# A change to a kernel

A Trainium2 kernel in Tile. Each change is traced through the code before it is run; then its result is given, and at the end why.

## The inputs

From the reference program:

~~~python
D_MODEL = 1024
BATCH = 1
SEQ = 512
DEPTH = 2
GRID_W = 64
CTX_LEN = 256
D_MIX = D_MODEL
D_RWKV = D_MIX // 4
RWKV_HEAD_DIM = 64
RWKV_HEADS = D_RWKV // RWKV_HEAD_DIM
DECAY_LORA = 64
ICL_LORA = 64
D_CONV = D_MIX // 4
CONV_WIDTH = 3
D_ATTN = D_MIX // 2
DIFF_HEAD_DIM = 64
DIFF_V_DIM = 2 * DIFF_HEAD_DIM
DIFF_HEADS = D_ATTN // DIFF_V_DIM
Q_BLOCK = 128
ROPE_THETA = 10000.0
ROPE_AXIS_DIM = DIFF_HEAD_DIM // 2
NORM_EPS = 1e-6
RWKV_GN_EPS = 64e-5
IN_SPLITS = (D_RWKV, D_RWKV, D_RWKV, DECAY_LORA, DECAY_LORA, ICL_LORA, ICL_LORA, D_RWKV,
             D_CONV, D_CONV, D_CONV, D_CONV,
             D_ATTN, D_ATTN, D_ATTN, D_ATTN)
D_IN = 4 * D_RWKV + 2 * DECAY_LORA + 2 * ICL_LORA + 4 * D_CONV + 4 * D_ATTN
CHUNK = 64
N_LEFT_CHUNKS = 8
BAND = (N_LEFT_CHUNKS + 1) * CHUNK
HEAD_DIM = 64
N_HEADS_A = 8
N_HEADS_B = 8
A_W = N_HEADS_A * HEAD_DIM
B_W = N_HEADS_B * HEAD_DIM
MIX_W = A_W + B_W
REL_CLIP = 256
LRU_WIDTH = D_MODEL
LRU_BLOCKS = 4
CONV_WIDTH_2 = 4
def setup_inputs(seed=0):
    out = dict(first_inputs(seed))
    for name, value in second_inputs(seed + 1).items():
        if name != "x":
            out[name + "_2"] = value
    return out
def setup_inputs(seed=0):
    import zlib
    import numpy as np
    out = dict(_drawn_inputs(seed))
    spreads = {}
    factors = {'rwkv_w_up': 5.761,
     'rwkv_ln_g': 3.906,
     'rwkv_ln_b': 30.235,
     'diff_subln_g': 2.734,
     'rg_b_a_2': 58.555,
     'rg_b_i_2': 27.394}
    for name, (base, spread) in spreads.items():
        noise = np.random.default_rng([zlib.crc32(name.encode()), seed]).standard_normal(out[name].shape)
        drawn = base * np.exp(spread * noise) if base else spread * noise
        out[name] = __import__('jax').numpy.asarray(drawn.astype(out[name].dtype))
    for name, factor in factors.items():
        out[name] = (out[name] * factor).astype(out[name].dtype)
    return out
~~~

## The kernel

This version passes the check below. Parts that the changes do not touch are left out, as marked.

~~~python
import math
from contextlib import ExitStack
import numpy as np
import concourse.bass as bass
import concourse.tile as tile
from concourse import mybir
F32 = mybir.dt.float32
F32R = mybir.dt.float32r
I32 = mybir.dt.int32
AF = mybir.ActivationFunctionType
ALU = mybir.AluOpType
AX = mybir.AxisListType
PSUM = bass.MemoryType.PSUM
DRAM = bass.MemoryType.DRAM
P = 128
D = 1024
KC = 8
TL = 512
TC = 256
T = TL + TC
DEPTH = 2
# ... lines 22 to 27 stand in the diff
    return v.reshape(v.shape[:-1] + (v.shape[-1] // P, P))
class Pack:
    def __init__(self):
        self.parts, self.off, self.n = [], {}, 0
    def add(self, name, arr):
        arr = np.ascontiguousarray(np.asarray(arr, np.float32))
        assert arr.shape[0] == P and arr.ndim == 2, (name, arr.shape)
        self.off[name] = (self.n, arr.shape[1])
        self.parts.append(arr)
# ... lines 37 to 62 left out
    same = (i[:, None] // 64) == (i[None, :] // 64)
# ... lines 64 to 89 left out
def param_pack(a):
    k = Pack()
    for l in range(DEPTH):
# ... lines 93 to 103 left out
        for n in ("norm_mix_pre_2", "norm_mix_post_2", "norm_ffn_pre_2", "norm_ffn_post_2"):
# ... lines 105 to 111 left out
def _wt(w, nk=8):
    K, N = w.shape
    return np.ascontiguousarray(w.reshape(K // (P * nk), nk, P, N // P, P).transpose(3, 0, 2, 1, 4))
def prep(inputs):
    a = {k: np.asarray(v) for k, v in inputs.items()}
    o = {}
    o["xT"] = np.ascontiguousarray(a["x"][0].T.reshape(KC, P, TL).transpose(1, 0, 2))
    o["ctxT"] = np.ascontiguousarray(a["ctx"][0].T.reshape(KC, P, TC).transpose(1, 0, 2))
    o["cc"] = np.ascontiguousarray(np.stack([a["c"][0], a["c_ctx"]], -1).reshape(KC, P, 2).transpose(1, 0, 2))
    o["modw"] = np.ascontiguousarray(a["mod_w"].reshape(2, KC, P, 6, 512).transpose(0, 3, 2, 1, 4))
# ... lines 122 to 126 left out
    o["win2"] = _wt(np.concatenate([aw[:, 0:1024], aw[:, 1536:2560]], 1))[:, 0]
    vw = np.concatenate([aw[:, 1024:1536], aw[:, 2560:3072]], 1)
    o["wv2"] = np.ascontiguousarray(vw.reshape(2, 4, P, 4, 256).transpose(3, 0, 2, 1, 4))
# ... lines 130 to 132 left out
    o["wout2"] = _wt(a["attn_w_out_2"][0])[:, 0]
    o["rgin"] = _wt(a["rg_w_in_2"][0])[:, 0]
    g = np.stack([a["rg_w_a_2"][0], a["rg_w_i_2"][0]], 1)
    o["rgg"] = np.ascontiguousarray(g.reshape(4, 2, 2, P, 256).transpose(0, 3, 1, 2, 4))
    o["rgout"] = _wt(a["rg_w_out_2"][0])[:, 0]
    o["fg"] = np.stack([_wt(a["ffn_w_gate_2"][l])[:, 0] for l in range(2)])
    o["fu"] = np.stack([_wt(a["ffn_w_up_2"][l])[:, 0] for l in range(2)])
    o["fd"] = np.stack([np.ascontiguousarray(a["ffn_w_down_2"][l].reshape(NF, P, KC, P).transpose(2, 1, 0, 3)) for l in range(2)])
# ... lines 141 to 145 left out
def _offsets():
    z = lambda *s: np.zeros(s, np.float32)
    dummy = dict(norm_pre_g=z(2, D), norm_post_g=z(2, D), mod_b=z(2, 3 * D), rwkv_w0=z(2, 2, 256), rwkv_a0=z(2, 2, 256),
                 rwkv_k_k=z(2, 256), rwkv_k_a=z(2, 256), rwkv_ln_g=z(2, 256), rwkv_ln_b=z(2, 256), rwkv_r_k=z(2, 4, 64),
                 conv_w=z(2, 3, 256), diff_subln_g=z(2, P), diff_lambda=z(2, 4, 64), norm_mix_pre_2=z(2, D),
                 norm_mix_post_2=z(2, D), norm_ffn_pre_2=z(2, D), norm_ffn_post_2=z(2, D), rg_conv_w_2=z(1, 4, 1, D),
                 rg_conv_b_2=z(1, D), rg_lambda_2=z(1, D), rg_b_a_2=z(1, 4, 256), rg_b_i_2=z(1, 4, 256))
    return param_pack(dummy).off, const_pack().off, const_pack0().off
class Kern:
# ... lines 155 to 175 left out
    def t(self, pool, shape, tag, bufs=1, dt=F32):
        self.uid += 1
        return pool.tile(list(shape), dt, tag=tag, name=f"{tag}_{self.uid}", bufs=bufs)
    def setup(self):
        nc = self.nc
        self.cp = self.pool("const")
        n = sum(w for _, w in self.poff.values())
        self.par = self.t(self.cp, [P, n], "par")
        n = sum(w for _, w in self.c0off.values())
        self.con0 = self.t(self.cp, [P, n], "con0")
        self.cct = self.t(self.cp, [P, KC, 2], "cct")
# ... lines 187 to 198 left out
    def load_w(self, src, nk=8, ncol=P, gain=None):
        nc = self.nc
        raw = self.t(self.wp, [P, nk, ncol], "wraw", self.wb[0])
        nc.sync.dma_start(out=raw, in_=src)
        hi = self.t(self.wp, [P, nk, ncol], "whi", self.wb[1], F32R)
        lo = self.t(self.wp, [P, nk, ncol], "wlo", self.wb[1], F32R)
        nc.scalar.copy(out=hi, in_=raw)
        nc.vector.tensor_tensor(out=lo, in0=raw, in1=hi.bitcast(F32), op=ALU.subtract)
        return hi, lo
    def split(self, hi, lo, src):
        self.nc.scalar.copy(out=hi, in_=src)
        self.nc.vector.tensor_tensor(out=lo, in0=src, in1=hi.bitcast(F32), op=ALU.subtract)
    def gemm(self, ps, wl, mov, total=None):
        nc = self.nc
        tot = sum(nk for _, _, nk in wl)
        kc = 0
        for hi, lo, nk in wl:
            for k in range(nk):
                for (w, sel) in ((hi, 0), (hi, 1), (lo, 0)):
                    for pp, mv in zip(ps, mov):
                        nc.tensor.matmul(pp, lhsT=w[:, k, :], rhs=mv(kc)[sel], start=(kc == 0 and w is hi and sel == 0),
                                         stop=(kc == tot - 1 and w is lo))
                kc += 1
    def rsqrt_cols(self, pool, src, n, eps=None, floor=None):
        nc = self.nc
        T_ = lambda s, dt=F32: self.t(pool, [P, 24], "rq" + s, 2, dt)[:, 0:n]
        v, m, y = T_("v"), T_("m"), T_("y")
        if eps is not None:
            nc.vector.tensor_scalar(out=v, in0=src, scalar1=float(eps), scalar2=None, op0=ALU.add)
        else:
            nc.vector.tensor_scalar(out=v, in0=src, scalar1=float(floor), scalar2=None, op0=ALU.max)
        nc.vector.tensor_scalar(out=m.bitcast(I32), in0=v.bitcast(I32), scalar1=1, scalar2=None, op0=ALU.logical_shift_right)
        nc.vector.tensor_scalar(out=y.bitcast(I32), in0=m.bitcast(I32), scalar1=-1.0, scalar2=float(0x5F3759DF), op0=ALU.mult, op1=ALU.add)
        for _ in range(3):
            nc.vector.tensor_tensor(out=m, in0=y, in1=y, op=ALU.mult)
            nc.vector.scalar_tensor_tensor(out=m, in0=m, scalar=-0.5, in1=v, op0=ALU.mult, op1=ALU.mult)
            nc.vector.scalar_tensor_tensor(out=y, in0=m, scalar=1.5, in1=y, op0=ALU.add, op1=ALU.mult)
        return y
    def tok_sum(self, ps, sqs, n):
        nc = self.nc
        for b in range(n // P):
            for i, sq in enumerate(sqs):
                nc.tensor.matmul(ps[:, b:b + 1], lhsT=sq[:, b * P:b * P + P], rhs=self.c("ones")[:, 0:1], start=i == 0, stop=i == len(sqs) - 1)
    def bcast(self, pool, ps, cols, nb):
        nc = self.nc
        for b in range(nb):
            dg = self.t(pool, [P, P], "dg", 2)
            nc.vector.tensor_scalar(out=dg, in0=self.c("ident"), scalar1=cols[:, b:b + 1], scalar2=None, op0=ALU.mult)
            nc.tensor.matmul(ps[:, b * P:b * P + P], lhsT=self.c("ones"), rhs=dg, start=True, stop=True)
    def heads_bcast(self, pool, ps, cols):
# ... lines 249 to 292 left out
    def rw_keys(self, l, ks, st):
        nc, R, rp = self.nc, self.R, self.rp
        q = R["coef"]
        pt = self.t(self.pa, [P, 512], "ax", self.nax)
        for hp in range(2):
            sq = self.t(st, [P, T], "st", self.nst)
# ... lines 299 to 302 left out
        for hp in range(2):
            mm = [self.t(st, [P, T], "st", self.nst) for _ in range(2)]
# ... lines 305 to 321 left out
        ps = self.t(self.pa, [P, 8, 64], "ax", self.nax)
# ... lines 323 to 332 left out
    def rw_stage(self, l, d, st, with_y):
# ... lines 334 to 344 left out
        for j, src in ((0, "lw"), (1, "la")):
            ps = self.t(pa, [P, 512], "ax", self.nax)
            th = tmp()
# ... lines 348 to 353 left out
        th, ta = outs
# ... lines 355 to 367 left out
        nc.scalar.activation(pi, cu, AF.Exp, scale=-1.0)
# ... lines 369 to 440 left out
        W = self.t(rp, [P, 8, 64], "W", self.rb)
        ps = self.t(pa, [P, 8, 64], "tx", 1)
# ... lines 443 to 508 left out
    def rw_readout(self, l, tb, zsrc, pool, ax, put):
# ... lines 510 to 519 left out
        ps = ax()
        nc.tensor.matmul(ps, lhsT=self.c("cen"), rhs=yc, start=True, stop=True)
        nc.scalar.copy(out=yc, in_=ps)
        nc.scalar.activation(y1, ps, AF.Square, scale=0.125)
        pt = ax()
        for hp in range(2):
# ... lines 526 to 529 left out
        ps = ax()
# ... lines 531 to 536 left out
        for hp in range(2):
# ... lines 538 to 542 left out
        ps = ax()
        nc.tensor.matmul(ps, lhsT=self.c("bd"), rhs=bp, start=True, stop=True)
# ... lines 545 to 547 left out
        for hp in range(2):
            nc.sync.dma_start(out=k1[:, hp * 256:hp * 256 + 256], in_=zsrc[hp][:, col])
        nc.vector.scalar_tensor_tensor(out=yc, in0=yc, scalar=0.5, in1=k1, op0=ALU.mult, op1=ALU.mult)
        for hp in range(2):
# ... lines 552 to 555 left out
        nc.scalar.activation(sc, self.cct, AF.Tanh, scale=0.5)
# ... lines 557 to 563 left out
    def mod_block(self, l, nb):
        nc = self.nc
        ps = self.t(self.pm, [P, 512], "mm", self.nmm)
        for pcx in range(4):
            hi, lo = self.load_w(self.i["modw"][l, nb, :, pcx * 2:pcx * 2 + 2, :], nk=2, ncol=512)
# ... lines 569 to 574 left out
        pt = self.t(self.pm, [P, 4, 2], "mm", self.nmm)
# ... lines 576 to 579 left out
    def prenorm_mod(self, l, x, hp_):
        nc = self.nc
        hi = self.t(hp_, [P, KC, T], "hhi", 1, F32R)
        lo = self.t(hp_, [P, KC, T], "hlo", 1, F32R)
        grp = ((slice(0, 512), 0), (slice(512, 768), 1))
        tp = self.pool("pn", es=self.pes)
        pt = self.t(self.pm, [P, 512], "mm", self.nmm)
        sq = self.t(tp, [P, KC, T], "sq")
        for kc in range(KC):
            nc.scalar.activation(sq[:, kc, :], x[:, kc, :], AF.Square, scale=1.0 / 32)
        self.tok_sum(pt, [sq[:, kc, :] for kc in range(KC)], T)
        cols = self.rsqrt_cols(self.cp, pt[:, 0:6], 6, eps=EPS)
# ... lines 592 to 597 left out
        for kc in range(KC):
# ... lines 599 to 605 left out
    def proj(self, w, lat=True, ctx=True):
        hi, lo = self.h
        wh, wl = self.load_w(w)
        ps, mv = [], []
        out = [None, None]
        for g, (on, s) in enumerate(((lat, slice(0, 512)), (ctx, slice(512, 768)))):
# ... lines 612 to 618 left out
    def silu2(self, dst, ps, pool):
        nc = self.nc
        n = ps.shape[-1]
        th = self.t(pool, [P, 512], "sth", 1)[:, 0:n]
        nc.scalar.activation(th, ps, AF.Tanh, scale=0.5)
        nc.vector.scalar_tensor_tensor(out=dst, in0=th, scalar=1.0, in1=ps, op0=ALU.add, op1=ALU.mult)
    def layer(self, l):
        nc, tc = self.nc, self.tc
        last = l == DEPTH - 1
        W = self.i["win"][l]
# ... lines 629 to 639 left out
        with ExitStack() as es:
# ... lines 641 to 682 left out
            rput(R["la"], self.proj(W[7]))
            for n, base, cx in (("r", 0, ctxo), ("v", 4, True)):
                for hp in range(2):
                    s = ST()
                    rput(s, self.proj(W[base + hp], ctx=cx))
# ... lines 688 to 692 left out
            for hp in range(2):
                ps = self.proj(W[8 + hp], ctx=ctxo)
# ... lines 695 to 702 left out
            for j in range(2):
                pc_ = self.proj(W[12 + j], ctx=ctxo)
# ... lines 705 to 707 left out
                ph = self.proj(W[14 + j], ctx=ctxo)
# ... lines 709 to 716 left out
                pb = self.proj(W[10 + j], ctx=ctxo)
                for a, b, g in seqs:
                    nc.vector.scalar_tensor_tensor(out=y[:, a:b], in0=pb[g], scalar=0.5, in1=y[:, a:b], op0=ALU.mult, op1=ALU.mult)
                pz = self.proj(W[16 + j], ctx=ctxo)
# ... lines 721 to 726 left out
            for h in range(4):
                for base, nm in ((18, "q"), (22, "k")):
                    cx = ctxo or nm == "k"
                    ps = self.proj(W[base + h], ctx=cx)
# ... lines 731 to 742 left out
                ps = self.proj(W[30 + h], ctx=ctxo)
# ... lines 744 to 750 left out
            hi, lo = self.h
            for half in range(2):
                pcs = [self.load_w(self.i["wv"][l, half, p_], nk=4, ncol=256) for p_ in range(2)]
                for b in range(6):
                    ps = self.t(self.pm, [P, 512], "mm", self.nmm)[:, 0:256]
                    tk = slice(b * 128, b * 128 + 128)
                    for kc in range(8):
                        wh, wl = pcs[kc // 4]
                        k = kc % 4
                        nc.tensor.matmul(ps, lhsT=hi[:, kc, tk], rhs=wh[:, k, :], start=kc == 0, stop=False)
                        nc.tensor.matmul(ps, lhsT=hi[:, kc, tk], rhs=wl[:, k, :], start=False, stop=False)
                        nc.tensor.matmul(ps, lhsT=lo[:, kc, tk], rhs=wh[:, k, :], start=False, stop=kc == 7)
# ... lines 763 to 772 left out
    def attn_phase(self, l, es):
# ... lines 774 to 778 left out
        self.yh = [(self.t(yp, [P, T], f"yhi{c}", 1, F32R), self.t(yp, [P, T], f"ylo{c}", 1, F32R)) for c in range(8)]
        n = TL if last else T
        with ExitStack() as e2:
            p2 = self.pool("ps2", space=PSUM, es=e2)
            pa = self.pool("paa", space=PSUM, es=e2)
            self.pm, self.nmm = pa, 1
            ap = self.pool("at", es=e2)
            AXT = lambda: self.t(pa, [P, 512], "ax", 2)
# ... lines 787 to 794 left out
            nc.vector.tensor_tensor(out=nlam, in0=ex[:, 1:2], in1=ex[:, 0:1], op=ALU.subtract)
# ... lines 796 to 798 left out
            for tb in range(1 if last else 0, 3):
                self.rw_readout(l, tb, (D_["zr0"], D_["zr1"]), ap, AXT,
                                lambda hp, col, y: self.split(self.yh[hp][0][:, col], self.yh[hp][1][:, col], y))
            for c, nm in ((2, "yc0"), (3, "yc1")):
                y = self.t(ap, [P, T], "qkr", 2)
                nc.sync.dma_start(out=y[:, 0:n], in_=D_[nm][:, 0:n])
                self.split(self.yh[c][0][:, 0:n], self.yh[c][1][:, 0:n], y[:, 0:n])
            for h in range(4):
                qk = {}
                for nm in ("q", "k"):
# ... lines 809 to 811 left out
                    a, b = self.t(ap, [P, T], nm + "hi", 2, F32R), self.t(ap, [P, T], nm + "lo", 2, F32R)
                    if nm == "q":
                        nc.vector.tensor_scalar(out=raw[:, 0:m], in0=raw[:, 0:m], scalar1=0.125, scalar2=None, op0=ALU.mult)
                    self.split(a[:, 0:m], b[:, 0:m], raw[:, 0:m])
                    qk[nm] = (a, b)
# ... lines 817 to 819 left out
                vh, vl = self.t(ap, [P, 6, 128], "vhi", 2, F32R), self.t(ap, [P, 6, 128], "vlo", 2, F32R)
                self.split(vh, vl, vr)
# ... lines 822 to 825 left out
                for qp in range(2 if last else 3):
                    k0 = 0 if qp < 2 else 512
                    nk = T - k0
                    nb = nk // 128
# ... lines 830 to 834 left out
                    for qi in range(2):
                        q0 = qp * 256 + qi * 128
                        for j in range(2):
                            r = slice(j * 64, j * 64 + 64)
                            s = self.t(p2, [P, 1024], "s2", 2)[:, 0:nk]
                            for a, b in ((0, min(nk, 512)), (512, nk)):
                                if b <= a:
                                    continue
                                for i, (x, y) in enumerate(((0, 0), (0, 1), (1, 0))):
                                    nc.tensor.matmul(s[:, a:b], lhsT=qk["q"][x][r, q0:q0 + 128], rhs=qk["k"][y][r, k0 + a:k0 + b],
# ... lines 845 to 847 left out
                            nc.scalar.activation(e[:, 0:nk], s, AF.Exp, bias=mx[:, qi, j:j + 1], accum_out=sm[:, qi, j:j + 1])
                            pe[qi, j] = e
                    for qi in range(2):
                        rc = self.t(ap, [P, 1], "rc", 4)
                        nc.vector.reciprocal(out=rc, in_=sm[:, qi, 1:2])
                        nc.vector.scalar_tensor_tensor(out=rc, in0=rc, scalar=nlam, in1=sm[:, qi, 0:1], op0=ALU.mult, op1=ALU.mult)
                        nc.vector.reciprocal(out=rs0[:, qp * 2 + qi:qp * 2 + qi + 1], in_=sm[:, qi, 0:1])
                        A = self.t(ap, [P, T], "A", 2)
                        p0, p1 = pe[qi, 0][:, 0:nk], pe[qi, 1][:, 0:nk]
                        nc.vector.tensor_scalar(out=p1, in0=p1, scalar1=rc, scalar2=None, op0=ALU.mult)
                        nc.gpsimd.tensor_tensor(out=A[:, 0:nk], in0=p1, in1=p0, op=ALU.add)
                        for b0 in range(0, nb, 4):
                            b1 = min(nb, b0 + 4)
                            pt = AXT()
                            for b in range(b0, b1):
                                nc.tensor.transpose(pt[:, (b - b0) * 128:(b - b0) * 128 + 128], A[:, b * 128:b * 128 + 128], self.c("ident"))
                            p3 = pt[:, 0:(b1 - b0) * 128].rearrange("p (a b) -> p a b", b=128)
                            hi_ = ath[:, b0:b1, qi * 128:qi * 128 + 128]
                            nc.scalar.copy(out=hi_, in_=p3)
                            nc.vector.tensor_tensor(out=atl[:, b0:b1, qi * 128:qi * 128 + 128], in0=p3, in1=hi_.bitcast(F32), op=ALU.subtract)
                    po = self.t(pa, [P, 512], "po", 1)[:, 0:256]
                    vb0 = 6 - nb
                    for b in range(nb):
                        for i, (x, y) in enumerate(((vh, ath), (vh, atl), (vl, ath))):
                            nc.tensor.matmul(po, lhsT=x[:, vb0 + b, :], rhs=y[:, b, :], start=b == 0 and i == 0, stop=b == nb - 1 and i == 2)
                    cs = slice(qp * 256, qp * 256 + 256)
                    nc.scalar.activation(osq[:, cs], po, AF.Square, scale=128.0 ** -0.5)
                    nc.scalar.activation(osb[:, cs], po, AF.Copy, scale=sg)
                pv = self.t(pa, [P, 512], "po", 1)
                self.tok_sum(pv, [osq[:, 0:n]], n)
# ... lines 878 to 881 left out
                cols = self.rsqrt_cols(self.cp, v_, n // P, eps=EPS)
                nc.vector.tensor_tensor(out=cols, in0=cols, in1=r_, op=ALU.mult)
                nc.vector.tensor_tensor(out=osb[:, 0:n], in0=osb[:, 0:n], in1=z[:, 0:n], op=ALU.mult)
                for a in range(0, n, 512):
                    b = min(n, a + 512)
                    bc = AXT()
                    self.bcast(ap, bc, cols[:, a // P:b // P], (b - a) // P)
                    nc.vector.tensor_tensor(out=osb[:, a:b], in0=bc[:, 0:b - a], in1=osb[:, a:b], op=ALU.mult)
                self.split(self.yh[4 + h][0][:, 0:n], self.yh[4 + h][1][:, 0:n], osb[:, 0:n])
            if l == 0:
                for nb in range(4, 6):
                    self.mod_block(0, nb)
                for nb in range(6):
                    self.mod_block(1, nb)
    def post_gemm(self, pieces, mov, grp, x, y, gain, nh, np_):
        nc = self.nc
        n = x.shape[-1]
        acc = self.t(np_, [P, n], "acc")
        wide = [slice(0, 512)] + ([slice(512, n)] if n > 512 else [])
        def put(m, s, p_):
            nc.vector.tensor_copy(out=y[:, m, s], in_=p_)
            if m == 0:
                nc.scalar.activation(acc[:, s], p_, AF.Square, scale=1.0 / 32)
            else:
                sq = self.t(np_, [P, 512], "sq", 2)[:, 0:s.stop - s.start]
                nc.scalar.activation(sq, p_, AF.Square, scale=1.0 / 32)
                nc.gpsimd.tensor_tensor(out=acc[:, s], in0=acc[:, s], in1=sq, op=ALU.add)
        for m in range(KC - nh):
            wl = [self.load_w(ap, nk=nk) + (nk,) for ap, nk in pieces(m)]
            ps = [self.t(self.pm, [P, 512], "mm", self.nmm)[:, 0:s.stop - s.start] for s in wide]
# ... lines 912 to 946 stand in the diff
        last = l == DEPTH - 1
        n = TL if last else T
        self.xes = ExitStack()
        xpool = self.pool("x", side="right", es=self.xes)
        self.x = x = self.t(xpool, [P, KC, n], "x")
# ... lines 952 to 956 left out
        with ExitStack() as e2:
            self.pm = self.pool("pmo", space=PSUM, es=e2)
            self.nmm, self.nt = 4, ("nt", 1)
            op = self.pool("op", es=e2)
            gg = self.t(op, [P, KC, 2], "gg")
            nc.vector.tensor_tensor(out=gg, in0=self.mod[l][:, 16:24, :], in1=self.pc(f"norm_post_g{l}", 0, 8).unsqueeze(2).broadcast_to([P, KC, 2]), op=ALU.mult)
            y = self.t(op, [P, KC, n], "y")
            grp = [(slice(0, 256), 0), (slice(256, 512), 0)] + ([] if last else [(slice(512, 768), 1)])
            for _ in self.post_gemm(lambda m: [(self.i["wout"][l, m], 8)], lambda kc, s: (self.yh[kc][0][:, s], self.yh[kc][1][:, s]),
                                    grp, x, y, lambda m, g: gg[:, m, g:g + 1], 2, op):
                pass
    def prenorm_half(self, s, gname, l):
        nc = self.nc
        hi, lo = self.h
        for kc in range(KC):
            g = self.pc(f"{gname}{l}", kc)
            nc.scalar.activation(hi[:, kc, s], self.x[:, kc, s], AF.Copy, scale=g)
            nc.vector.scalar_tensor_tensor(out=lo[:, kc, s], in0=self.x[:, kc, s], scalar=g, in1=hi[:, kc, s].bitcast(F32), op0=ALU.mult, op1=ALU.subtract)
        b = s.start // P
        cols = self.sq_stats(self.x, s, self.np_)
        nc.vector.tensor_copy(out=self.rsc[:, b:b + 2], in_=cols)
        bc = self.t(self.pm, [P, 512], *self.nt)[:, 0:256]
        self.bcast(self.np_, bc, cols, 2)
        nc.scalar.copy(out=self.rsb[:, s], in_=bc)
    def new_h(self):
# ... lines 982 to 996 stand in the diff
            y = self.t(self.pool("yo", es=es), [P, KC, TL], "yout")
            if nxt is not None:
                self.new_h()
            for s, g in self.post_gemm(wpieces, mov, [(slice(0, 256), 0), (slice(256, 512), 0)], self.x, y,
                                       lambda m, g: self.pc(f"{gname}{l}", m), nh, self.np_):
                if nxt is not None:
                    self.prenorm_half(s, *nxt)
                elif self.out is not None:
                    self.nc.sync.dma_start(out=self.out[:, :, s], in_=self.x[:, :, s])
    def second_setup(self, es):
# ... lines 1007 to 1009 left out
        self.np_ = self.pool("nrm", es=es)
        self.hp_ = self.pool("h2", es=es)
    def attn2(self):
        nc = self.nc
        with ExitStack() as es:
            yp = self.pool("y2", es=es)
            yh = [(self.t(yp, [P, TL], f"yhi{c}", 1, F32R), self.t(yp, [P, TL], f"ylo{c}", 1, F32R)) for c in range(8)]
            with ExitStack() as e2:
                pa = self.pm = self.pool("pa2", space=PSUM, es=e2)
                self.nmm, self.nt = 2, ("ax", 6)
                AXT = lambda: self.t(pa, [P, 512], "ax", 6)
                ap = self.pool("a2", es=e2)
                self.new_h()
                for s in (slice(0, 256), slice(256, 512)):
                    self.prenorm_half(s, "norm_mix_pre_2", 0)
                hi, lo = self.h
                tri = self.t(ap, [P, 128], "tri", 1, F32R)
                m8 = self.t(ap, [P, 128], "m8", 1, F32R)
                nc.vector.tensor_scalar(out=m8, in0=self.c("ones"), scalar1=-8.0, scalar2=None, op0=ALU.mult)
                tr32 = self.t(ap, [P, 512], "w1", 3)[:, 0:128]
# ... lines 1030 to 1073 stand in the diff
                for hd in range(9):
                    hp, e = hd // 2, hd % 2
# ... lines 1076 to 1084 stand in the diff
                    if prev is not None:
                        hp, e = (hd - 1) // 2, (hd - 1) % 2
# ... lines 1087 to 1094 stand in the diff
        for b in range(4):
            q = slice(b * 128, 512)
            s = slice(self.OFF[b], self.OFF[b + 1])
            for i, (x, y) in enumerate(((vhi, ph), (vhi, pl), (vlo, ph))):
                self.nc.tensor.matmul(po[:, q], lhsT=x[:, b, c64], rhs=y[:, s], start=b == 0 and i == 0, stop=b == 3 and i == 2)
        return po
    def chunk_attn(self, ap, AXT, qk, hp, vhi, vlo, c64):
        nc = self.nc
        (qh, ql), (kh, kl) = qk
        hs = (slice(0, 64), slice(64, 128))
        bts, pth, ptl = [], [], []
        for e in range(2):
# ... lines 1107 to 1110 left out
            bts.append(bt)
            pth.append(self.t(ap, [P, 1280], "pth", 2, F32R))
            ptl.append(self.t(ap, [P, 1280], "ptl", 2, F32R))
        for qb in range(4):
            nk = (qb + 1) * 128
            q = slice(qb * 128, qb * 128 + 128)
            ss = []
            for e in range(2):
                h = hs[e]
                ps = AXT()
                for i, (x, y) in enumerate(((qh, kh), (qh, kl), (ql, kh))):
                    nc.tensor.matmul(ps[:, 0:nk], lhsT=x[h, q], rhs=y[h, 0:nk], start=i == 0, stop=i == 2)
                s = self.t(ap, [P, 512], "w1", 3)
                mx = self.t(ap, [P, 1], "mx", 4)
                nc.vector.tensor_tensor_reduce(out=s[:, 0:nk], in0=ps[:, 0:nk], in1=bts[e][:, 512 - nk:512], scale=1.0, scalar=-3e38, op0=ALU.add,
# ... lines 1126 to 1128 left out
                nc.scalar.activation(s[:, 0:nk], s[:, 0:nk], AF.Exp, scale=0.125, bias=mx, accum_out=sm)
                nc.vector.reciprocal(out=sm, in_=sm)
                nc.vector.tensor_scalar(out=s[:, 0:nk], in0=s[:, 0:nk], scalar1=sm, scalar2=None, op0=ALU.mult)
                ss.append(s)
            for e in range(2):
                pt = AXT()
                for b in range(qb + 1):
                    nc.tensor.transpose(pt[:, b * 128:b * 128 + 128], ss[e][:, b * 128:b * 128 + 128], self.c("ident"))
                for b in range(qb + 1):
                    o = self.OFF[b] + (qb - b) * 128
                    d = slice(o, o + 128)
                    nc.scalar.copy(out=pth[e][:, d], in_=pt[:, b * 128:b * 128 + 128])
                    nc.vector.tensor_tensor(out=ptl[e][:, d], in0=pt[:, b * 128:b * 128 + 128], in1=pth[e][:, d].bitcast(F32), op=ALU.subtract)
        return [self.av(AXT, vhi, vlo, c64, pth[e], ptl[e]) for e in range(2)]
# ... lines 1143 to 1145 left out
    def stick_front(self, ap, AXT, qk, e):
        nc = self.nc
        (qh, ql), (kh, kl) = qk
        h = slice(e * 64, e * 64 + 64)
        nh = self.t(ap, [P, 1280], "pth", 2, F32R)
        nl = self.t(ap, [P, 1280], "ptl", 2, F32R)
        b13, b2, b0 = AXT(), AXT(), AXT()
        zz = {3: b13[:, 384:512], 2: b2[:, 0:256], 1: b13[:, 0:384], 0: b0}
        for kb in (3, 2, 1, 0):
# ... lines 1155 to 1157 left out
            for i, (x, y) in enumerate(((kh, qh), (kh, ql), (kl, qh))):
                mm = nc.tensor.matmul(zp, lhsT=x[h, kb * 128:kb * 128 + 128], rhs=y[h, q], start=i == 0 and kb != 1, stop=i == 2,
                                      skip_group_check=kb in (1, 3))
                if i == 0 and kb == 3:
                    first = mm
                if i == 0 and kb == 1:
                    self.tc.add_manual_dep(mm.ins, first.ins.name, mybir.DependencyInfo(mybir.DependencyClass.NoSync, mybir.DependencyReason.DATA),
# ... lines 1165 to 1167 left out
            a = self.t(ap, [P, 512], "w1", 3)[:, 0:n]
            nc.vector.scalar_tensor_tensor(out=a, in0=t1, scalar=-16.0, in1=zp, op0=ALU.mult, op1=ALU.add)
            nc.scalar.activation(a, a, AF.Exp, scale=0.125)
# ... lines 1171 to 1174 left out
            self.split(nh[:, s], nl[:, s], t1)
        return zz, nh, nl
    def stick_back(self, ap, AXT, front, vhi, vlo, c64, tri, m8):
        nc = self.nc
        zz, nh, nl = front
        wh, wl = self.t(ap, [P, 1280], "wh", 1, F32R), self.t(ap, [P, 1280], "wl", 1, F32R)
        for kb in (3, 2, 1, 0):
# ... lines 1182 to 1184 left out
            for w, k2 in lst:
                for src in (nh, nl):
# ... lines 1187 to 1189 left out
            nc.scalar.activation(w, zp, AF.Exp, scale=0.125)
            self.keep(w)
            s = slice(self.OFF[kb], self.OFF[kb + 1])
            self.split(wh[:, s], wl[:, s], w)
        return self.av(AXT, vhi, vlo, c64, wh, wl)
    def ffn(self, l):
        nc = self.nc
        with ExitStack() as es:
# ... lines 1198 to 1217 stand in the diff
            pa = self.pool("pa3", space=PSUM, es=es)
            yp = self.pool("y3", es=es)
            yh = [(self.t(yp, [P, TL], f"yhi{c}", 1, F32R), self.t(yp, [P, TL], f"ylo{c}", 1, F32R)) for c in range(8)]
            with ExitStack() as e2:
                rp = self.pool("rg", es=e2)
                W = lambda tag, b=2: self.t(rp, [P, 512], tag, b)
# ... lines 1224 to 1227 left out
                nc.scalar.activation(sp, sp, AF.Exp, scale=-1.0)
                nc.scalar.activation(sp, sp, AF.Ln, bias=1.0)
                nc.vector.tensor_scalar(out=s2, in0=lam, scalar1=-1.0, scalar2=0.0, op0=ALU.mult, op1=ALU.max)
                nc.vector.tensor_tensor(out=sp, in0=sp, in1=s2, op=ALU.add)
                nc.vector.tensor_scalar(out=s2, in0=sp, scalar1=2.0, scalar2=None, op0=ALU.mult)
                m4 = self.t(rp, [P, 8], "m4")
                nc.vector.tensor_scalar(out=m4, in0=sp, scalar1=-4.0, scalar2=None, op0=ALU.mult)
# ... lines 1235 to 1247 stand in the diff
                        for k in range(3):
                            sft = 3 - k
                            nc.vector.scalar_tensor_tensor(out=xc[:, sft:], in0=xr[:, 0:512 - sft], scalar=cw(k), in1=xc[:, sft:], op0=ALU.mult, op1=ALU.add)
                        a, b = self.t(rp, [P, 512], "xch", 3, F32R), self.t(rp, [P, 512], "xcl", 3, F32R)
                        self.split(a, b, xc)
                        xcs.append(xc)
                        xhl.append((a, b))
                    gw = [self.load_w(self.i["rgg"][blk, :, gi], nk=2, ncol=256) for gi in range(2)]
                    for j in range(2):
                        c = blk * 2 + j
                        th = []
                        for gi in range(2):
                            ps = self.t(pa, [P, 512], "ax", 3)
                            wh, wl = gw[gi]
                            cs = slice(j * 128, j * 128 + 128)
                            for kc in range(2):
                                nc.tensor.matmul(ps, lhsT=wh[:, kc, cs], rhs=xhl[kc][0], start=kc == 0, stop=False)
                                nc.tensor.matmul(ps, lhsT=wh[:, kc, cs], rhs=xhl[kc][1], start=False, stop=False)
                                nc.tensor.matmul(ps, lhsT=wl[:, kc, cs], rhs=xhl[kc][0], start=False, stop=kc == 1)
                            t = W(f"g{gi}")
                            nc.scalar.activation(t, ps, AF.Tanh, scale=0.5, bias=hb[:, gi * 8 + c:gi * 8 + c + 1])
                            th.append(t)
                        s = W("s")
                        nc.scalar.activation(s, th[0], AF.Tanh, scale=s2[:, c:c + 1], bias=s2[:, c:c + 1])
                        q = W("q")
                        nc.scalar.activation(q, th[0], AF.Exp, scale=m4[:, c:c + 1], bias=m4[:, c:c + 1])
                        nc.vector.tensor_scalar(out=q, in0=q, scalar1=0.5, scalar2=0.5, op0=ALU.mult, op1=ALU.add)
                        t = th[0]
                        nc.vector.scalar_tensor_tensor(out=t, in0=s, scalar=1.0, in1=q, op0=ALU.add, op1=ALU.mult)
                        nc.vector.tensor_scalar(out=t, in0=t, scalar1=-1.0, scalar2=2.0, op0=ALU.mult, op1=ALU.add)
                        nc.vector.tensor_tensor(out=q, in0=q, in1=t, op=ALU.mult)
                        nc.scalar.activation(s, s, AF.Sqrt)
                        u = th[1]
                        nc.vector.scalar_tensor_tensor(out=u, in0=u, scalar=1.0, in1=xcs[j], op0=ALU.add, op1=ALU.mult)
                        nc.vector.tensor_tensor(out=s, in0=s, in1=q, op=ALU.mult)
                        nc.vector.tensor_tensor(out=u, in0=u, in1=s, op=ALU.mult)
# ... lines 1284 to 1292 stand in the diff
                        nc.scalar.activation(g, g, AF.Tanh, scale=math.sqrt(2.0 / math.pi))
# ... lines 1294 to 1300 stand in the diff
        K.setup()
        K.dp = K.pool("dram", space=DRAM)
        with ExitStack() as e1:
            K.wp, K.wb = K.pool("wts", es=e1), (3, 2)
            cp1 = K.pool("const1", es=e1)
            K.con = K.t(cp1, [P, sum(w for _, w in K.coff.values())], "con")
# ... lines 1307 to 1322 left out
def kernel(**inputs):
# ... lines 1324 to 1328 left out
    out = nc.dram_tensor("out_0_dram", (P, KC, TL), F32, kind="ExternalOutput").ap()
# ... lines 1330 to 1334 left out
~~~

## The check

Each version is built for the chip and then run in the instruction-level simulator with its race detector on. The run must end, and the outputs must be finite and agree with the reference within bounds. A version can fail by a data race, a semaphore race, a deadlock, NaN or inf, wrong values, a read of memory that it has not written, or a refusal by the build. The simulator fills memory that was never written with NaN and refuses most reads of bytes that still belong to an earlier tile. Tile gives a tile its slot at its first write; tiles of one tag take their slots in the order in which the code first writes them, while other ready work may be reordered; a deadlock over slots is found when the kernel is built. The race detector takes semaphore waits and drains, with what follows from them, as order. Queue order serves between TensorE's matmuls and transposes, except in the row-tile case below; on another engine it does not order a compute instruction's write after an earlier compute instruction's read, whatever the distance. It also counts as data races, when nothing orders them, two engines on one PSUM bank and 32-partition quadrant, reads included; two matmuls from different row tiles of one tiling mode into one bank and quadrant; and two Pool instructions in which different Q7 cores both read or both write the same 16 partitions, the cores being counted from each operand's start partition. A wait on an engine's compute instruction covers its earlier compute instructions. Most reads of SBUF or PSUM bytes last written under another tensor's name are refused, padding included.

## Change 1, to the kernel above

~~~diff
--- before.py
+++ after.py
@@ -22,6 +22,7 @@
 DFF = 2816
 NF = DFF // P
 EPS = 1e-6
+HALVES = (slice(0, 256), slice(256, 512))
 GN_EPS = 64e-5
 def _cols(v):
     v = np.asarray(v, np.float32)
@@ -912,35 +913,32 @@
             self.gemm(ps, wl, [lambda kc, s=s: mov(kc, s) for s in wide])
             for s, p_ in zip(wide, ps):
                 put(m, s, p_)
-        wls = [[self.load_w(ap, nk=nk) + (nk,) for ap, nk in pieces(m)] for m in range(KC - nh, KC)]
         for s, g in grp:
             for m in range(KC - nh, KC):
-                ps = self.t(self.pm, [P, 512], "mm", self.nmm)[:, 0:256]
-                self.gemm([ps], wls[m - KC + nh], [lambda kc: mov(kc, s)])
+                wl = [self.load_w(ap, nk=nk) + (nk,) for ap, nk in pieces(m)]
+                ps = self.t(self.pm, [P, 512], "mm", self.nmm)[:, 0:s.stop - s.start]
+                self.gemm([ps], wl, [lambda kc: mov(kc, s)])
                 put(m, s, ps)
         for s, g in grp:
+            nb = (s.stop - s.start) // P
             pt = self.t(self.pm, [P, 512], *self.nt)
-            self.tok_sum(pt, [acc[:, s]], 256)
-            cols = self.rsqrt_cols(self.cp, pt[:, 0:2], 2, eps=EPS)
-            bc = self.t(self.pm, [P, 512], *self.nt)[:, 0:256]
-            self.bcast(np_, bc, cols, 2)
+            self.tok_sum(pt, [acc[:, s]], nb * P)
+            cols = self.rsqrt_cols(self.cp, pt[:, 0:nb], nb, eps=EPS)
+            bc = self.t(self.pm, [P, 512], *self.nt)[:, 0:nb * P]
+            self.bcast(np_, bc, cols, nb)
             for m in range(KC):
                 nc.vector.scalar_tensor_tensor(out=y[:, m, s], in0=y[:, m, s], scalar=gain(m, g), in1=bc, op0=ALU.mult, op1=ALU.mult)
-                nc.vector.tensor_tensor(out=x[:, m, s], in0=x[:, m, s], in1=y[:, m, s], op=ALU.add)
+                nc.gpsimd.tensor_tensor(out=x[:, m, s], in0=x[:, m, s], in1=y[:, m, s], op=ALU.add)
             yield s, g
     def sq_stats(self, x, s, np_):
-        nc = self.nc
         n = s.stop - s.start
-        acc = self.t(np_, [P, n], "acc2", 1)
+        pt = self.t(self.pm, [P, 512], *self.nt)
+        sqs = []
         for kc in range(KC):
-            if kc == 0:
-                nc.scalar.activation(acc, x[:, kc, s], AF.Square, scale=1.0 / 32)
-            else:
-                sq = self.t(np_, [P, 512], "sq", 2)[:, 0:n]
-                nc.scalar.activation(sq, x[:, kc, s], AF.Square, scale=1.0 / 32)
-                nc.gpsimd.tensor_tensor(out=acc, in0=acc, in1=sq, op=ALU.add)
-        pt = self.t(self.pm, [P, 512], *self.nt)
-        self.tok_sum(pt, [acc], n)
+            sq = self.t(np_, [P, 256], "sq8", 4)[:, 0:n]
+            self.nc.scalar.activation(sq, x[:, kc, s], AF.Square, scale=1.0 / 32)
+            sqs.append(sq)
+        self.tok_sum(pt, sqs, n)
         return self.rsqrt_cols(self.cp, pt[:, 0:n // P], n // P, eps=EPS)
     def outproj_phase(self, l, es):
         nc = self.nc
@@ -982,15 +980,11 @@
         self.h = (self.t(self.hp_, [P, KC, TL], "hhi", 1, F32R), self.t(self.hp_, [P, KC, TL], "hlo", 1, F32R))
         self.rsb = self.t(self.np_, [P, TL], "rsb", 1)
         self.rsc = self.t(self.np_, [P, 4], "rsc", 2)
-    def proj2(self, w):
-        return self.proj2m([w], False)[0]
-    def proj2m(self, ws, halves=True):
+    def proj2(self, w, s=slice(0, 512)):
         hi, lo = self.h
-        wl = [self.load_w(w) for w in ws]
-        ps = [self.t(self.pm, [P, 512], "mm", self.nmm) for _ in ws]
-        for s in ((slice(0, 256), slice(256, 512)) if halves else (slice(0, 512),)):
-            for p_, (wh, wl_) in zip(ps, wl):
-                self.gemm([p_[:, s]], [(wh, wl_, 8)], [lambda kc: (hi[:, kc, s], lo[:, kc, s])])
+        wh, wl = self.load_w(w)
+        ps = self.t(self.pm, [P, 512], "mm", self.nmm)[:, 0:s.stop - s.start]
+        self.gemm([ps], [(wh, wl, 8)], [lambda kc: (hi[:, kc, s], lo[:, kc, s])])
         return ps
     def gemm_out(self, wpieces, mov, gname, l, nh, nxt):
         with ExitStack() as es:
@@ -1030,44 +1024,48 @@
                 nc.gpsimd.memset(tr32, -8.0)
                 nc.gpsimd.affine_select(out=tr32, in_=tr32, pattern=[[-1, 128]], compare_op=ALU.is_ge, fill=0.0, base=0, channel_multiplier=1)
                 nc.vector.tensor_copy(out=tri, in_=tr32)
-                def values(part, g):
+                def values(part, g, halves=1):
                     vhi = self.t(ap, [P, 4, 256], "vhi", 2, F32R)
                     vlo = self.t(ap, [P, 4, 256], "vlo", 2, F32R)
-                    pcs = [self.load_w(self.i["wv2"][part * 2 + g, p_], nk=4, ncol=256) for p_ in range(2)]
-                    for b in range(4):
-                        ps = self.t(self.pm, [P, 512], "mm", self.nmm)[:, 0:256]
-                        tk = slice(b * 128, b * 128 + 128)
-                        for kc in range(8):
-                            wh, wl = pcs[kc // 4]
-                            k = kc % 4
-                            nc.tensor.matmul(ps, lhsT=hi[:, kc, tk], rhs=wh[:, k, :], start=kc == 0, stop=False)
-                            nc.tensor.matmul(ps, lhsT=hi[:, kc, tk], rhs=wl[:, k, :], start=False, stop=False)
-                            nc.tensor.matmul(ps, lhsT=lo[:, kc, tk], rhs=wh[:, k, :], start=False, stop=kc == 7)
-                        rc = self.rsc[:, b:b + 1]
-                        nc.scalar.activation(vhi[:, b, :], ps, AF.Copy, scale=rc)
-                        nc.vector.scalar_tensor_tensor(out=vlo[:, b, :], in0=ps, scalar=rc, in1=vhi[:, b, :].bitcast(F32),
-                                                       op0=ALU.mult, op1=ALU.subtract)
-                    return vhi, vlo
-                def queries_keys(part, hp):
-                    qk = []
-                    for w in range(2):
-                        ps = self.proj2(self.i["win2"][part * 8 + w * 4 + hp])
-                        a, b = self.t(ap, [P, 512], f"qk{w}hi", 2, F32R), self.t(ap, [P, 512], f"qk{w}lo", 2, F32R)
-                        t = self.t(ap, [P, 512], "w1", 3)
-                        nc.vector.tensor_tensor(out=t, in0=ps, in1=self.rsb, op=ALU.mult)
-                        self.split(a, b, t)
-                        qk.append((a, b))
-                    return qk
+                    for b0 in range(0, 4, 4 // halves):
+                        pcs = [self.load_w(self.i["wv2"][part * 2 + g, p_], nk=4, ncol=256) for p_ in range(2)]
+                        for b in range(b0, b0 + 4 // halves):
+                            ps = self.t(self.pm, [P, 512], "mm", self.nmm)[:, 0:256]
+                            tk = slice(b * 128, b * 128 + 128)
+                            for kc in range(8):
+                                wh, wl = pcs[kc // 4]
+                                k = kc % 4
+                                nc.tensor.matmul(ps, lhsT=hi[:, kc, tk], rhs=wh[:, k, :], start=kc == 0, stop=False)
+                                nc.tensor.matmul(ps, lhsT=hi[:, kc, tk], rhs=wl[:, k, :], start=False, stop=False)
+                                nc.tensor.matmul(ps, lhsT=lo[:, kc, tk], rhs=wh[:, k, :], start=False, stop=kc == 7)
+                            rc = self.rsc[:, b:b + 1]
+                            nc.scalar.activation(vhi[:, b, :], ps, AF.Copy, scale=rc)
+                            nc.vector.scalar_tensor_tensor(out=vlo[:, b, :], in0=ps, scalar=rc, in1=vhi[:, b, :].bitcast(F32),
+                                                           op0=ALU.mult, op1=ALU.subtract)
+                        yield vhi, vlo
+                def queries_keys(part, hp, halves=1):
+                    qk = [(self.t(ap, [P, 512], f"qk{w}hi", 2, F32R), self.t(ap, [P, 512], f"qk{w}lo", 2, F32R)) for w in range(2)]
+                    n = 512 // halves
+                    for s in [slice(i * n, i * n + n) for i in range(halves)]:
+                        for w in range(2):
+                            ps = self.proj2(self.i["win2"][part * 8 + w * 4 + hp], s)
+                            t = self.t(ap, [P, 512], "w1", 3)[:, 0:n]
+                            nc.vector.tensor_tensor(out=t, in0=ps, in1=self.rsb[:, s], op=ALU.mult)
+                            self.split(qk[w][0][:, s], qk[w][1][:, s], t)
+                        yield qk
                 def put(part, hp, e, po):
                     yy = yh[part * 4 + hp]
                     h = slice(e * 64, e * 64 + 64)
                     nc.scalar.copy(out=yy[0][h, :], in_=po[h, :])
                     nc.vector.tensor_tensor(out=yy[1][h, :], in0=po[h, :], in1=yy[0][h, :].bitcast(F32), op=ALU.subtract)
                 c64 = lambda hp: slice(hp % 2 * 128, hp % 2 * 128 + 128)
+                pre = [values(0, 0, 2), queries_keys(0, 0, 2), queries_keys(0, 1, 2)]
+                for _ in range(2):
+                    v, *qks = [next(g) for g in pre]
                 for hp in range(4):
-                    if hp % 2 == 0:
-                        v = values(0, hp // 2)
-                    qk = queries_keys(0, hp)
+                    if hp == 2:
+                        v = next(values(0, 1))
+                    qk = qks[hp] if hp < 2 else next(queries_keys(0, hp))
                     for e, po in enumerate(self.chunk_attn(ap, AXT, qk, hp, *v, c64(hp))):
                         put(0, hp, e, po)
                 vs, prev = [None, None], None
@@ -1076,9 +1074,9 @@
                     front = None
                     if hd < 8:
                         if hd % 4 == 0:
-                            vs[hp // 2] = values(1, hp // 2)
+                            vs[hp // 2] = next(values(1, hp // 2))
                         if e == 0:
-                            qk = queries_keys(1, hp)
+                            qk = next(queries_keys(1, hp))
                         if hd == 0:
                             self.tc.keep_in_program_order(nc.scalar.preload_act_table_set("natural_log_exp_and_others"))
                         front = self.stick_front(ap, AXT, qk, e)
@@ -1087,8 +1085,8 @@
                         put(1, hp, e, self.stick_back(ap, AXT, prev, *vs[hp // 2], c64(hp), tri, m8))
                     prev = front
             self.pm = self.pool("pm2", space=PSUM, es=self.es2)
-            self.nmm, self.nt = 4, ("nt", 1)
-            self.gemm_out(lambda m: [(self.i["wout2"][m], 8)], lambda kc, s: (yh[kc][0][:, s], yh[kc][1][:, s]), "norm_mix_post_2", 0, 3, ("norm_ffn_pre_2", 0))
+            self.nmm, self.nt = 3, ("nt", 2)
+            self.gemm_out(lambda m: [(self.i["wout2"][m], 8)], lambda kc, s: (yh[kc][0][:, s], yh[kc][1][:, s]), "norm_mix_post_2", 0, 6, ("norm_ffn_pre_2", 0))
     OFF = (0, 512, 896, 1152, 1280)
     def av(self, AXT, vhi, vlo, c64, ph, pl):
         po = AXT()
@@ -1198,20 +1196,24 @@
             fp = self.pool("ffn", es=es)
             ah = self.t(fp, [P, NF, TL], "ah", 1, F32R)
             al = self.t(fp, [P, NF, TL], "al", 1, F32R)
-            nf = 2
-            pre = self.proj2m([self.i[n][l, m] for m in range(nf) for n in ("fg", "fu")][0:3])
-            for m in range(NF):
-                pg = pre.pop(0) if pre else self.proj2(self.i["fg"][l, m])
-                g, th = self.t(fp, [P, 512], "g", 2), self.t(fp, [P, 512], "th", 1)
-                nc.vector.tensor_tensor(out=g, in0=pg, in1=self.rsb, op=ALU.mult)
+            def unit(m, s):
+                n = s.stop - s.start
+                g, th = self.t(fp, [P, 512], "g", 2)[:, 0:n], self.t(fp, [P, 512], "th", 1)[:, 0:n]
+                pg = self.proj2(self.i["fg"][l, m], s)
+                nc.vector.tensor_tensor(out=g, in0=pg, in1=self.rsb[:, s], op=ALU.mult)
                 nc.scalar.activation(th, g, AF.Tanh, scale=0.5)
                 nc.vector.scalar_tensor_tensor(out=g, in0=th, scalar=1.0, in1=g, op0=ALU.add, op1=ALU.mult)
-                nc.gpsimd.tensor_tensor(out=g, in0=g, in1=self.rsb, op=ALU.mult)
-                pu = pre.pop(0) if pre else self.proj2(self.i["fu"][l, m])
+                nc.gpsimd.tensor_tensor(out=g, in0=g, in1=self.rsb[:, s], op=ALU.mult)
+                pu = self.proj2(self.i["fu"][l, m], s)
                 nc.vector.scalar_tensor_tensor(out=th, in0=pu, scalar=0.5, in1=g, op0=ALU.mult, op1=ALU.mult)
-                self.split(ah[:, m, :], al[:, m, :], th)
+                self.split(ah[:, m, s], al[:, m, s], th)
+            for s in HALVES:
+                for m in range(3):
+                    unit(m, s)
+            for m in range(3, NF):
+                unit(m, slice(0, 512))
             self.gemm_out(lambda m: [(self.i["fd"][l, m, :, a:b, :], b - a) for a, b in ((0, 8), (8, 16), (16, 22))],
-                          lambda kc, s: (ah[:, kc, s], al[:, kc, s]), "norm_ffn_post_2", l, 1, ("norm_mix_pre_2", 1) if l == 0 else None)
+                          lambda kc, s: (ah[:, kc, s], al[:, kc, s]), "norm_ffn_post_2", l, 2, ("norm_mix_pre_2", 1) if l == 0 else None)
     def rglru(self):
         nc = self.nc
         with ExitStack() as es:
@@ -1235,13 +1237,26 @@
                 hb = self.t(rp, [P, 16], "hb")
                 nc.vector.tensor_scalar(out=hb[:, 0:8], in0=self.pc("rg_b_a_2", 0, 8), scalar1=0.5, scalar2=None, op0=ALU.mult)
                 nc.vector.tensor_scalar(out=hb[:, 8:16], in0=self.pc("rg_b_i_2", 0, 8), scalar1=0.5, scalar2=None, op0=ALU.mult)
+                def xr_part(xr, c, s):
+                    px = self.proj2(self.i["rgin"][8 + c], s)
+                    nc.vector.tensor_tensor(out=xr[:, s], in0=px, in1=self.rsb[:, s], op=ALU.mult)
+                def gate_part(gn, c, s):
+                    pg = self.proj2(self.i["rgin"][c], s)
+                    nc.vector.tensor_tensor(out=gn[:, s], in0=pg, in1=self.rsb[:, s], op=ALU.mult)
+                xrs, gns = {c: W("xr", 4) for c in range(4)}, {c: W("gn", 2) for c in range(2)}
+                for s in HALVES:
+                    for c in range(4):
+                        xr_part(xrs[c], c, s)
+                    for c in range(2):
+                        gate_part(gns[c], c, s)
                 for blk in range(4):
                     xcs, xhl = [], []
                     for j in range(2):
                         c = blk * 2 + j
-                        px = self.proj2(self.i["rgin"][8 + c])
-                        xr = W("xr", 1)
-                        nc.vector.tensor_tensor(out=xr, in0=px, in1=self.rsb, op=ALU.mult)
+                        if c not in xrs:
+                            xrs[c] = W("xr", 4)
+                            xr_part(xrs[c], c, slice(0, 512))
+                        xr = xrs[c]
                         xc = W("xc", 3)
                         cw = lambda k: self.pc("rg_conv_w", k * 8 + c)
                         nc.vector.tensor_scalar(out=xc, in0=xr, scalar1=cw(3), scalar2=self.pc("rg_conv_b_2", c), op0=ALU.mult, op1=ALU.add)
@@ -1284,9 +1299,10 @@
                         nc.vector.tensor_scalar(out=q, in0=q, scalar1=2.0, scalar2=-1.0, op0=ALU.mult, op1=ALU.add)
                         hs = W("hs")
                         nc.vector.tensor_tensor_scan(out=hs, data0=q, data1=u, initial=0.0, op0=ALU.mult, op1=ALU.add)
-                        pg = self.proj2(self.i["rgin"][c])
-                        g, gn = W("gt"), W("gn")
-                        nc.vector.tensor_tensor(out=gn, in0=pg, in1=self.rsb, op=ALU.mult)
+                        if c not in gns:
+                            gns[c] = W("gn", 2)
+                            gate_part(gns[c], c, slice(0, 512))
+                        g, gn = W("gt"), gns[c]
                         nc.scalar.activation(g, gn, AF.Square)
                         nc.vector.tensor_scalar(out=g, in0=g, scalar1=0.044715, scalar2=1.0, op0=ALU.mult, op1=ALU.add)
                         nc.gpsimd.tensor_tensor(out=g, in0=g, in1=gn, op=ALU.mult)
@@ -1294,7 +1310,7 @@
                         nc.vector.scalar_tensor_tensor(out=g, in0=g, scalar=1.0, in1=gn, op0=ALU.add, op1=ALU.mult)
                         nc.vector.scalar_tensor_tensor(out=g, in0=g, scalar=0.5, in1=hs, op0=ALU.mult, op1=ALU.mult)
                         self.split(yh[c][0], yh[c][1], g)
-            self.gemm_out(lambda m: [(self.i["rgout"][m], 8)], lambda kc, s: (yh[kc][0][:, s], yh[kc][1][:, s]), "norm_mix_post_2", 1, 3, ("norm_ffn_pre_2", 1))
+            self.gemm_out(lambda m: [(self.i["rgout"][m], 8)], lambda kc, s: (yh[kc][0][:, s], yh[kc][1][:, s]), "norm_mix_post_2", 1, 6, ("norm_ffn_pre_2", 1))
 def build(tc, aps, out, dbg=None, upto=99):
     with ExitStack() as es:
         K = Kern(es, tc, aps, out, dbg, upto)
~~~

### Trace

1. The hunks in order.
   - `HALVES` is a new constant.
   - `post_gemm` drops the preloaded `wls` and loads weights (`wraw`, `whi`, `wlo`) per group and m. It sizes `mm` by s, generalises 256 to nb, and moves the residual add from VectorE to Pool.
   - `sq_stats` drops `acc2` and the `sq` running sum. It now makes eight `sq8` tiles with bufs 4 and passes all eight to `tok_sum`.
   - `proj2` takes a slice, and `proj2m` goes.
   - `values` and `queries_keys` become generators, with halves=2 for the first three (`vhi`/`vlo`, `qk*hi`/`qk*lo`, `w1`).
   - `pm2` changes from 4+1 to 3+2 banks, and nh goes from 3 to 6.
   - `ffn` gains `unit(m, s)` and its nh goes from 1 to 2.
   - `rglru` gains `xr` with 4 slots, and prefilled halves of `xr` and `gn`.

2. `post_gemm` weights. The ffn pieces give three `load_w` calls before one `gemm`. The bufs are at least partly unseen after phase one, where `wb` is (3, 2). With 2 `whi` slots, could piece 3 block? Its first write waits for piece 1's release. Piece 1's last readers are the matmuls kc 0..7, which need piece 1, `mov` and their `mm` tile, and nothing of piece 3. They can run before piece 3 exists, so the wait is met. The old wide loop has the same shape. The reload per group adds traffic and repeats the copy and the subtract of `load_w`, and `lambda kc: mov(kc, s)` is called inside the same trip, so s is current.

3. `post_gemm` Pool add: `nc.gpsimd.tensor_tensor(out=x[:, m, s], in0=x[:, m, s], in1=y[:, m, s], ...)`. Both x and y are SBUF tiles. The PSUM operand `bc` stays in the VectorE line above. The Trainium skill (PSUM) bars GpSimd only from PSUM, so the operands are legal. All start at partition 0, so each Q7 core keeps to its own 16 partitions. The y read follows the VectorE write across engines, and Tile places that semaphore. Closed.

4. nh = 6 with grp of two halves. The wide loop runs m = 0, 1 and the half loop runs m = 2..7. `put` at m = 0 writes all of `acc` (0:512) by `AF.Square`, and later m add to it. `pt` columns 0:2 and `bc` 0:256 match nb = 2. Shapes agree.

5. `sq_stats`, run by hand for s = 0:256, so n = 256 and n // P = 2. The lines are `sq = self.t(np_, [P, 256], "sq8", 4)[:, 0:n]`, `activation(sq, x[:, kc, s], AF.Square, ...)`, `sqs.append(sq)`, then after the loop `self.tok_sum(pt, sqs, n)`.
   - kc = 0..3 first-write sq0..sq3 and take slots 0..3.
   - kc = 4 needs a fifth slot. Its first write must wait for the release of one of sq0..sq3.
   - A release depends on all accessors of that tile.

6. The readers of sq0, from `tok_sum`: `for b in range(n // P): for i, sq in enumerate(sqs): matmul(ps[:, b:b+1], lhsT=sq[:, b*P:b*P+P], ..., start=i == 0, stop=i == len(sqs)-1)`. For n = 256:
   - b = 0 reads sq0, sq1, ..., sq7 at columns 0:128.
   - b = 1 reads sq0, ..., sq7 at columns 128:256.

   So sq0's last reader is (b=1, i=0), which stands after (b=0, i=7) in the code. (b=0, i=7) reads sq7, the eighth tile.

7. Does that close a cycle? With TensorE kept in code order on this bank:
   - the write of sq4 waits for sq0's release;
   - the release waits for matmul (1,0);
   - (1,0) stands behind (0,4) on the queue;
   - (0,4) waits for the write of sq4.

   That is a cycle. sq1, sq2 and sq3 give no escape, since their b = 1 reads are later still. Had the loops been nested the other way, or had n been 128, sq0 could go free after one matmul. Neither holds: `prenorm_half` passes 256-wide slices, so b takes 0 and 1.

8. Could the scheduler move (1,0) in front of (0,4) and so free sq0? The two write different columns, `ps[:, 1:2]` and `ps[:, 0:1]`, of one bank, and (1,0) needs only sq0. If no edge held it, (1,0) would be ready. It carries start=True, however. The Trainium skill (PSUM) states that such a matmul clears the written bits of the whole 2 KiB bank on the quadrants written. Column 0's group would then be open after i = 0..3. Its i = 4 matmul, with start False, would find its bits clear and overwrite. Column 0 would hold only kc 4..7, roughly half the mean square, so the rsqrt would be wrong by about the square root of 2 for 128 tokens. On the chip that path ends in wrong values; it does not end in a pass.

9. Which path applies? `prenorm_mod` in the passing code calls `tok_sum` with T = 768 and eight squares in one bank. It has the same open-group hazard and gives right values, which fits same-bank start matmuls being held in code order. There all eight squares lie in one tile with one slot, so no wait for a slot arises. `stick_front` adds a manual edge between two groups of one bank, but the later one there has start False, so it does not settle the start=True case. Keeping order is the better reading, and the build then finds the slot cycle.

10. Was the old form free of this? It summed into the single `acc2`, and each `sq` (2 slots) was read once by the Pool add, in order. `tok_sum` had one source. The wait chain that recycled slots per kc went away with the Pool adds.

11. `values` / `queries_keys`. `pre` steps once for half 0 and once for half 1. `vhi` is one tile written at b = 0, 1 and then b = 2, 3. The `qk0hi` tiles of hp 0 and hp 1 fill the 2 slots. The hp = 2 tile is first written after hp 0's attention in code order, and hp 0's readers need no tile of hp 2. `mm` has 2 slots, each drained after its own gemm. `w1` slices of 256 are written before they are read. `v, *qks` gives two entries, used for hp < 2. Closed.

12. `pm2` holds 3+2 = 5 banks, and `pa3` "ax" 3 makes 8 in `rglru`. `pa2` with 2+6 is also 8. The total is unchanged.

13. `ffn`. `unit` writes `ah[:, m, s]` for m 0..2 in both halves and m 3..21 in full, so all 22 are covered. `pg` and `pu` are drained in order. The Pool multiply takes g and `rsb`, both SBUF. Closed.

14. `rglru`. xrs c = 0..3 hold the 4 `xr` slots. c = 4 is first written in blk 2, after blk 0's reads of c = 0. `gn` c = 2 comes after c = 0's tail in code order. Both halves are written before `xc` reads the full 512. SBUF grows by 6 KiB for `xr`, and no total can be formed.

15. Weighing. The first `sq_stats` call is in `attn2`, through `prenorm_half`. Eight live `sq8` tiles in four slots, all read again in the second pass of `tok_sum`, cannot be served in code order. The forecast is a slot deadlock found at build. The lesser alternative is reordered groups, which would not pass either. The other hunks close.

Verdict before the run: it deadlocks (chance of passing: 4 in 100).

### Result

The version deadlocked.

~~~text
DeadlockException: Deadlock detected!
Tile w2_2778_14913 (needed by I-14914, InstDMACopy from kernel.py::1106) is waiting for a slot of tag 'w2' of pool 'a22623' (bufs=3); all of that tag's slots are held by w2_2727_14701, w2_2730_14707, w2_2775_14907.
Tile sq8_2633_14151 (needed by I-14152, InstActivation from kernel.py::939) is waiting for a slot of tag 'sq8' of pool 'nrm2603' (bufs=4); all of that tag's slots are held by sq8_2629_14143, sq8_2630_14145, sq8_2631_14147, sq8_2632_14149.
Tile mm_2678_14357 (needed by I-14358, InstMatmult from kernel.py::220) is waiting for a slot of tag 'mm' of pool 'pa22622' (bufs=2); all of that tag's slots are held by mm_2669_14293, mm_2670_14320.
Tile wraw_2702_14501 (needed by I-14502, InstDMACopy from kernel.py::203) is waiting for a slot of tag 'wraw' of pool 'wts22602' (bufs=2); all of that tag's slots are held by wraw_2694_14460, wraw_2699_14495.
Tile whi_2695_14462 (needed by I-14464, InstTensorCopy from kernel.py::206) is waiting for a slot of tag 'whi' of pool 'wts22602' (bufs=3); all of that tag's slots are held by whi_2676_14353, whi_2681_14388, whi_2690_14427.
If the tiles on a line above must be live at the same time, raise bufs= for their tag or give some of them another tag.
  line 1346, in kernel: with tile.TileContext(nc) as tc:
~~~

## Trying a fix

Steps 5 to 7 found this fault: `sq8_2633` is the fifth square, blocked by the four `sq8` slots of `nrm2603`, whose second 128-column reads follow the first group's last square. A repair must let one group finish within its slots; eight 128-column tiles do so in the same bytes. No other printed `tok_sum` call has this slip.

~~~diff
--- before.py
+++ after.py
@@ -934,10 +934,12 @@
         n = s.stop - s.start
         pt = self.t(self.pm, [P, 512], *self.nt)
-        sqs = []
-        for kc in range(KC):
-            sq = self.t(np_, [P, 256], "sq8", 4)[:, 0:n]
-            self.nc.scalar.activation(sq, x[:, kc, s], AF.Square, scale=1.0 / 32)
-            sqs.append(sq)
-        self.tok_sum(pt, sqs, n)
+        for b in range(n // P):
+            a = s.start + b * P
+            sqs = []
+            for kc in range(KC):
+                sq = self.t(np_, [P, P], "sq8", 8)
+                self.nc.scalar.activation(sq, x[:, kc, a:a + P], AF.Square, scale=1.0 / 32)
+                sqs.append(sq)
+            self.tok_sum(pt[:, b:b + 1], sqs, P)
         return self.rsqrt_cols(self.cp, pt[:, 0:n // P], n // P, eps=EPS)
     def outproj_phase(self, l, es):
~~~

All eight squares of a block now have slots, and each is read by one matmul, so the next block waits only on matmuls that can finish. The groups still open and close one after another. The tag keeps 4 KiB per partition. The `mm`, `wraw`, `whi` and `w2` waits look like followers of the missing column scales. A second fault hidden by the early stop, or an SBUF total swollen by the `xr` tiles, remains possible but less likely. Chance of passing: 82 in 100.

The patched version passed the check.

The run confirms that eight 128-column squares per block end the slot cycle; the patched version was not run on a chip. The patch cures the fault for the check, and the running sum stays gone. It gives up the 256-wide square: each half now takes sixteen activations instead of eight. The pass shows that no second fault stops the check and that the `xr` tiles fit, but no hunk was tested alone.

## Why change 1 failed

The rule, from the code and the described slot release: a tile keeps its slot until all its accessors are done, so the tiles needed before the first release must not outnumber the slots. Before the change, `acc2` was the one tile that `tok_sum` read, and each `sq` was free after its single Pool add, so two slots served.

On a chip. The build stops while the instructions are being ordered, so no program exists and nothing reaches a chip.

The trace in hindsight. Steps 5 to 7 decided it. Step 2 has a false number: "With 2 `whi` slots" against bufs=3 for `whi` in the message's pool; its conclusion does not depend on it. Step 7 has a small miscount: with the squares in the outer loop and n = 256, sq0 would go free after two matmuls, (0,0) and (1,0), not after one; only n = 128 gives one. The cycle it finds does not rest on that. Step 9 rested on an inference about how the builder orders start matmuls in one bank. The deadlock makes held order likely, and the pass fits it, since the patched version still puts two start=True groups into one bank of `pt`, through an unchanged `tok_sum`. The wrong-values path of step 8 did not occur. The pass raises no complaint about the step 3 Pool add, the step 12 bank totals, or the steps 11, 13 and 14 prefills, all unchanged in the patched version.

To carry over. When a running sum is replaced by a list of tiles handed to a later loop, compare the tag's bufs with the number of tiles that must be live before the first one gets its last read, counting every pass of the consuming loop.
